# A change to a kernel

A Trainium2 kernel in Tile for eight cores. Each change is traced through the code before it is run; then its result is given, and at the end why.

## The inputs

From the reference program:

~~~python
D_MODEL = 2048
BATCH = 1
SEQ = 256
DEPTH = 2
N_EVEN = (DEPTH + 1) // 2
N_ODD = DEPTH // 2
RMS_EPS = 1e-6
HG_HEADS = 8
HG_KDIM = 128
HG_VDIM = D_MODEL // 2 // HG_HEADS
HG_CHUNK = 64
HG_K_TOTAL = HG_HEADS * HG_KDIM
HG_V_TOTAL = HG_HEADS * HG_VDIM
SB_HEADS = 8
SB_HEAD_DIM = D_MODEL // 2 // SB_HEADS
SB_BLOCK = 128
SB_TOTAL = SB_HEADS * SB_HEAD_DIM
AB_SIZES = (HG_K_TOTAL, HG_K_TOTAL, HG_V_TOTAL, HG_V_TOTAL, SB_TOTAL, SB_TOTAL, SB_TOTAL)
AB_IN_DIM = sum(AB_SIZES)
AB_SPLITS = tuple(int(v) for v in np.cumsum(AB_SIZES)[:-1])
MIX_WIDTH = HG_V_TOTAL + SB_TOTAL
POOL_WINDOWS = (2, 4, 8, 16)
N_POOL_GROUPS = len(POOL_WINDOWS)
POOL_GROUP = D_MODEL // N_POOL_GROUPS
FFN_HIDDEN = -(-8 * D_MODEL // (3 * 256)) * 256
kernel_name = 'hgrn2_stickbreak_pool_hybrid'
_drawn_inputs = setup_float32
def setup_float32(seed: int = 0) -> dict:
    key = jax.random.key(0)
    ks = jax.random.split(key, 14)
    f32 = jnp.float32
    nrm = lambda k, shape, fan_in: jax.random.normal(k, shape, f32) * (fan_in ** -0.5)
    return {
        'x': jax.random.normal(ks[0], (BATCH, SEQ, D_MODEL), f32),
        'mix_norm': 1.0 + 0.02 * jax.random.normal(ks[1], (DEPTH, D_MODEL), f32),
        'ffn_norm': 1.0 + 0.02 * jax.random.normal(ks[2], (DEPTH, D_MODEL), f32),
        'final_norm': 1.0 + 0.02 * jax.random.normal(ks[3], (D_MODEL,), f32),
        'ab_w_in': nrm(ks[4], (N_EVEN, D_MODEL, AB_IN_DIM), D_MODEL),
        'lb_logits': 0.1 * jax.random.normal(ks[5], (N_EVEN + 1, HG_K_TOTAL), f32),
        'hg_out_norm': 1.0 + 0.02 * jax.random.normal(ks[6], (N_EVEN, HG_VDIM), f32),
        'ab_w_out': nrm(ks[7], (N_EVEN, MIX_WIDTH, D_MODEL), MIX_WIDTH),
        'pool_w': nrm(ks[8], (N_ODD, N_POOL_GROUPS, POOL_GROUP, POOL_GROUP), POOL_GROUP),
        'pool_scale': 1.0 + 0.02 * jax.random.normal(ks[9], (N_ODD, D_MODEL), f32),
        'ffn_w_gate': nrm(ks[10], (DEPTH, D_MODEL, FFN_HIDDEN), D_MODEL),
        'ffn_w_up': nrm(ks[11], (DEPTH, D_MODEL, FFN_HIDDEN), D_MODEL),
        'ffn_w_down': nrm(ks[12], (DEPTH, FFN_HIDDEN, D_MODEL), FFN_HIDDEN),
    }
def setup_float32(seed=0):
    import zlib
    import numpy as np
    out = dict(_drawn_inputs(seed))
    spreads = {}
    factors = {'mix_norm': 2.741,
     'ffn_norm': 3.272,
     'final_norm': 2.939,
     'lb_logits': 8.0,
     'hg_out_norm': 6.301,
     'pool_scale': 4.78}
    for name, (base, spread) in spreads.items():
        noise = np.random.default_rng([zlib.crc32(name.encode()), seed]).standard_normal(out[name].shape)
        drawn = base * np.exp(spread * noise) if base else spread * noise
        out[name] = __import__('jax').numpy.asarray(drawn.astype(out[name].dtype))
    for name, factor in factors.items():
        out[name] = (out[name] * factor).astype(out[name].dtype)
    return out
def setup_inputs():
    return {k: jnp.asarray(v).astype(jnp.bfloat16) for k, v in setup_float32(0).items()}
~~~

## The kernel

This version passes the check below.

~~~python
import numpy as np
import ml_dtypes
import concourse.bass as bass
from concourse import mybir
BF = mybir.dt.bfloat16
F32 = mybir.dt.float32
U16 = mybir.dt.uint16
ALU = mybir.AluOpType
ACT = mybir.ActivationFunctionType
AX = mybir.AxisListType
D = 2048
EPS = 1e-6
FMIN = 2.75e-5
SYNC = mybir.DependencyInfo(mybir.DependencyClass.Sync, mybir.DependencyReason.DATA)
ALL8 = ("core_a", "core_b", "hbm")
def input_shard_spec():
    return {
        "ab_w_out": (None, None, ALL8),
        "ffn_norm": (None, ALL8),
        "final_norm": (ALL8,),
        "lb_logits": (None, ALL8),
        "pool_w": (None, ("core_a", "core_b"), None, "hbm"),
        "pool_scale": (None, ALL8),
        "ffn_w_gate": (None, None, ALL8),
        "ffn_w_up": (None, None, ALL8),
        "ffn_w_down": (None, ALL8, None),
        "ab_w_in": (None, None, ALL8),
    }
def _constants():
    i = np.arange(128)
    ident = np.eye(128, dtype=np.float32)
    band = np.zeros((4, 128, 3, 128), np.float32)
    for g, w in enumerate((2, 4, 8, 16)):
        d = i[None, :] - i[:, None]
        inw = (d >= 0) & (d < w)
        band[g, :, 0] = inw / np.minimum(i + 1, w)[None, :] - ident
        band[g, :, 1] = inw / w - ident
        band[g, :, 2] = (d + 128 < w) / w
    return band[:, :, 0].copy(), band[:, :, 1:].astype(ml_dtypes.bfloat16)
def kernel(tc, ins, outs):
    nc = tc.nc
    out = outs[0]
    band0_np, band_np = _constants()
    band0_d = nc.inline_tensor(band0_np, name="band0_d")
    band_d = nc.inline_tensor(band_np, name="band_d")
    import contextlib
    with contextlib.ExitStack() as es:
        cp = es.enter_context(tc.sbuf_pool(name="cp", bufs=1))
        tp = es.enter_context(tc.sbuf_pool(name="tp", bufs=2))
        pp = es.enter_context(tc.psum_pool(name="pp", bufs=8))
        early_stack = es.enter_context(contextlib.ExitStack())
        ep = early_stack.enter_context(tc.sbuf_pool(name="ep", bufs=1))
        w = ep.tile([128, 16, 896], BF, name="w")
        at = early_stack.enter_context(tc.sbuf_pool(name="at", bufs=2))
        def ps(shape, dt=F32):
            return pp.tile(shape, dt, name="ps", tag="ps")
        GROUPS = ((0, 128), (128, 192), (192, 256))
        KS = list(range(0, 16, 2)) + list(range(1, 16, 2))
        inflight = []
        def wload(out_, in_, after=(), depth=3):
            d = nc.sync.dma_start(out=out_, in_=in_)
            for o in ([inflight[-depth]] if len(inflight) >= depth else []) + list(after):
                tc.add_manual_dep(d.ins, o.ins.name,
                                  SYNC, reason="pace")
            inflight.append(d)
        x = ins["x"][0]
        cb = cp.tile([128, 256], BF, name="cb")
        ident, negm = cb[:, 0:128], cb[:, 128:256]
        nc.gpsimd.memset(ident, 1.0)
        nc.gpsimd.affine_select(out=ident, in_=ident, compare_op=ALU.is_equal, fill=0.0, base=0, pattern=[[1, 128]], channel_multiplier=-1)
        pid_v = nc.vector.partition_id()
        pid_a = nc.scalar.partition_id()
        pid_g = nc.gpsimd.partition_id()
        xs = [ep.tile([128, D], BF, name=f"xs{h}", tag=f"xs{h}") for h in range(2)]
        for i in range(2):
            nc.sync.dma_start(out=xs[0][:, 1024 * i:1024 * i + 1024], in_=x[0:128, 1024 * i:1024 * i + 1024])
        prm = ep.tile([16, 128], BF, name="prm")
        prm2 = ep.tile([8, 128], BF, name="prm2")
        nc.scalar.dma_start(out=prm[0:16, :], in_=ins["mix_norm"][0].rearrange("(a b) -> a b", b=128))
        nc.scalar.dma_start(out=prm2[0:4, :], in_=ins["ffn_norm"].rearrange("l (a b) -> (l a) b", b=128))
        nc.scalar.dma_start(out=prm2[4:6, :], in_=ins["lb_logits"][:, :])
        nc.scalar.dma_start(out=prm2[6:7, :], in_=ins["hg_out_norm"][:, :])
        nc.scalar.preload_act_table_set("natural_log_exp_and_others")
        wv = ins["ab_w_in"][0].rearrange("(k p) n -> p k n", p=128)
        for k in (0, 2, 4, 6, 8, 10, 12, 14, 15):
            e = k + (2 if k < 14 else 1)
            nc.sync.dma_start(out=w[:, k:e, :], in_=wv[:, k:e, :])
        nc.sync.dma_start(out=xs[1][:], in_=x[128:256, :])
        cf = cp.tile([128, 2, 128], F32, name="cf")
        nc.gpsimd.memset(negm, 0.0)
        nc.gpsimd.affine_select(out=negm, in_=negm, compare_op=ALU.is_gt, fill=-1e9, base=0, pattern=[[1, 128]], channel_multiplier=-1)
        nc.gpsimd.tensor_scalar(cf[:, 0], negm, -1.0, None, op0=ALU.max)
        nc.gpsimd.memset(cf[:, 1], -1.0)
        upper, nones = (cf[:, i] for i in range(2))
        hmask = cp.tile([128, 128], U16, name="hmask")
        xo = cp.tile([128, 2, 256], BF, name="xo")
        wo = cp.tile([128, 16, 256], BF, name="wo")
        def gu_pieces(l, tiles):
            return [(tiles[k // 2][:, k % 2, i, :], ins[n][l].rearrange("(k p) n -> p k n", p=128)[:, k, :])
                    for k in KS for i, n in enumerate(("ffn_w_gate", "ffn_w_up"))]
        def load(pieces, n, after=(), depth=4):
            for _ in range(min(n, len(pieces))):
                wload(*pieces.pop(0), after, depth=depth)
        def pack_lo(gul, k):
            nc.vector.tensor_copy(gul[1][:, k], gul[0][k // 2][:, k % 2, :, 640:704])
        def load_wd(l, t):
            v = ins["ffn_w_down"][l]
            for j in range(5):
                for n in range(0, 2048, 1024):
                    wload(t[j][:, n:n + 1024], v[128 * j:128 * j + 128, n:n + 1024], depth=4 if l else 3)
            for two in range(2):
                wload(t[5][64 * two:64 * two + 64, 0:1024], v[640:704, 1024 * two:1024 * two + 1024], depth=5)
            return t
        G1 = [cp.tile([128, 8, 264], BF, name=f"G1{h}") for h in range(2)]
        G2 = [cp.tile([128, 2080], BF, name=f"G2{h}") for h in range(2)]
        G4, G5, G7 = G1, G2, G1
        RS = [cp.tile([128, 2048], BF, name=f"RS{h}") for h in range(2)]
        PR = [cp.tile([128, 8, 128], BF, name=f"PR{h}") for h in range(2)]
        shared = [t[:] for t in G1 + G2 + RS + PR]
        with tc.collective(replica_groups=[list(range(8))], shared_outs=shared, sems=26) as cc:
            sems = iter(cc.sems)
            def send(dst, src):
                s = next(sems)
                n = cc.remote_dma_broadcast_einops(dst.bitcast(F32), src.bitcast(F32), remote_sem=s, repeat="R p f -> S p R f")
                cc.wait_inc(s, n, acquire=[dst])
            def scatter(dst, src):
                s = next(sems)
                n = cc.remote_dma_broadcast_einops(dst, src, remote_sem=s, rearrange="R p S f -> S p R f")
                cc.wait_inc(s, n, acquire=[dst])
            onesb = cp.tile([128, 128], BF, name="onesb")
            nc.vector.memset(onesb[:], 1.0)
            stg = [ep.tile([128, 8, 128], BF, name=f"stg{h}") for h in range(2)]
            atts = [ep.tile([128, 128], BF, name=f"atts{h}") for h in range(2)]
            pay1 = [ep.tile([128, 256], BF, name=f"pay1{h}") for h in range(2)]
            for h in range(2):
                nc.gpsimd.memset(stg[h][:], 0.0)
                nc.gpsimd.memset(atts[h][:], 0.0)
            khats = [ep.tile([128, 8, 128], BF, name=f"khat{h}") for h in range(2)]
            for h in range(2):
                nc.gpsimd.memset(khats[h][:], 0.0)
            pf = cp.tile([128, 32], F32, name="pf")
            sc = cp.tile([128, 16], F32, name="sc")
            mx, e0, e1, sm, lb, ob, nob, xmin, epsv, mhalf = (sc[:, i:i + 1] for i in range(10))
            nc.vector.memset(epsv, EPS)
            nc.vector.memset(mhalf, -0.5)
            def params0():
                pt = ps([128, 32], BF)
                nc.tensor.transpose(pt[:, 0:16], prm[:], ident[0:16, 0:16])
                nc.vector.tensor_copy(pf[:, 0:16], pt[:, 0:16])
            def params():
                nc.vector.scalar_tensor_tensor(hmask[:], negm, 0.0, ident, op0=ALU.is_ge, op1=ALU.add)
                pt = ps([128, 32], BF)
                nc.tensor.transpose(pt[:, 0:7], prm2[0:7, :], ident[0:7, 0:7])
                nc.vector.tensor_copy(pf[:, 16:23], pt[:, 0:7])
                nc.vector.tensor_tensor(mx, pf[:, 20:21], pf[:, 21:22], op=ALU.max)
                nc.vector.tensor_scalar(mx, mx, -1.0, None, op0=ALU.mult)
                nc.scalar.activation(e0, pf[:, 20:21], ACT.Exp, bias=mx)
                nc.scalar.activation(e1, pf[:, 21:22], ACT.Exp, bias=mx)
                nc.vector.tensor_tensor(sm, e0, e1, op=ALU.add)
                nc.vector.reciprocal(sm, sm)
                nc.vector.tensor_tensor(lb, e0, sm, op=ALU.mult)
                nc.vector.tensor_tensor(ob, e1, sm, op=ALU.mult)
                nc.vector.tensor_scalar(nob, ob, -1.0, None, op0=ALU.mult)
                nc.vector.tensor_scalar(xmin, lb, -1.0, FMIN, op0=ALU.mult, op1=ALU.add)
                nc.vector.tensor_scalar(xmin, xmin, 1.8e-35, None, op0=ALU.max)
                nc.scalar.activation(xmin, xmin, ACT.Ln)
            hgn = pf[:, 22:23]
            def rstd_of(ssq, name):
                ms = tp.tile([128, 1], F32, name="ms" + name, tag="ms")
                nc.vector.tensor_scalar(ms[:], ssq, 1.0 / D, EPS, op0=ALU.mult, op1=ALU.add)
                r = cp.tile([128, 1], F32, name="rstd" + name)
                nc.gpsimd.tensor_tensor(r[:], ms[:], mhalf, op=ALU.pow)
                return r
            hT = [ep.tile([128, 16, 128], BF, name=f"hT{h}") for h in range(2)]
            def rstd_x(h):
                sq = tp.tile([128, 3], F32, name="sqx")
                junk = tp.tile([128, 1024], BF, name="junk", tag="st")
                junk2 = tp.tile([128, 1024], BF, name="junk2", tag="act")
                for i in (1, 2):
                    cols = slice(512 * i + 512, 512 * i + 1024)
                    nc.vector.scalar_tensor_tensor(junk2[:, cols.start - 1024:cols.stop - 1024], xs[h][:, cols], 1.0, xs[h][:, cols], op0=ALU.mult, op1=ALU.mult, accum_out=sq[:, i:i + 1])
                    yield
                nc.scalar.activation(junk[:], xs[h][:, 0:1024], ACT.Square, accum_out=sq[:, 0:1])
                yield
                ss = tp.tile([128, 1], F32, name="ssx")
                nc.vector.tensor_reduce(ss[:], sq[:], axis=AX.X, op=ALU.add)
                r = tp.tile([128, 1], F32, name="rx")
                nc.scalar.activation(r[:], ss[:], ACT.Ln, scale=1.0 / D, bias=epsv)
                nc.scalar.activation(r[:], r[:], ACT.Exp, scale=-0.5)
                return r
            def transpose_x(h):
                pt = {}
                for c0, c1 in ((0, 6), (6, 10), (10, 16)):
                    pt[c0] = ps([128, 8, 128], BF)
                    for c in range(c0, c1):
                        nc.tensor.transpose(pt[c0][:, c - c0, :], xs[h][:, 128 * c:128 * c + 128], ident)
                def by_dve(c0, q):
                    nc.vector.tensor_tensor(hT[h][:, q:q + 3, :], pt[c0][:, q - c0:q - c0 + 3, :],
                                            pf[:, q:q + 3].unsqueeze(2).to_broadcast([128, 3, 128]), op=ALU.mult)
                by_dve(0, 0)
                by_dve(0, 3)
                for c in range(6, 10):
                    nc.scalar.activation(hT[h][:, c, :], pt[6][:, c - 6, :], ACT.Copy, scale=pf[:, c:c + 1])
                yield
                by_dve(10, 10)
                yield
                by_dve(10, 13)
            Rx = [ep.tile([128, 1, 128], F32, name=f"Rx{h}") for h in range(2)]
            def split_diag(dg, r):
                nc.vector.tensor_scalar(dg[:, 0], ident, r[:], None, op0=ALU.mult)
                nc.vector.scalar_tensor_tensor(dg[:, 1], ident, r[:], dg[:, 0], op0=ALU.mult, op1=ALU.subtract)
            def row_sums(p, dg):
                for i in range(2):
                    nc.tensor.matmul(p[:], onesb[:], dg[:, i], start=i == 0, stop=i == 1)
            def norm_x(h):
                r = yield from rstd_x(h)
                dg = tp.tile([128, 2, 128], BF, name="dg")
                split_diag(dg, r)
                yield
                pr = ps([128, 128])
                row_sums(pr, dg)
                nc.vector.tensor_copy(Rx[h][:, 0, :], pr[:])
            def warm(n):
                p = ps([128, 512])
                for _ in range(n):
                    nc.tensor.matmul(p[:, 0:128], onesb[:], onesb[:], start=True, stop=True)
            slot_v = [nc.vector.snap((pid_v * 7 + j) % 8) for j in range(7)]
            slot_a = [nc.scalar.snap((pid_a * 7 + j) % 8) for j in range(7)]
            marks = {}
            def evac_all(h, pj):
                done = []
                for j in (0, 4, 1, 5, 2, 6, 3):
                    p = pj[j // 4][:, j % 4, :].unsqueeze(1)
                    if j >= 4:
                        d = nc.scalar.copy(stg[h][:, bass.ds(slot_a[j], 1), :], p)
                    else:
                        d = nc.vector.tensor_copy(stg[h][:, bass.ds(slot_v[j], 1), :], p)
                    for o, e in done:
                        if o != (j >= 4):
                            tc.declare_no_dep(d.ins, e.ins, reason="different slots")
                    done.append((j >= 4, d))
                marks["evac"] = done[4][1]
                return [d for _, d in done[-2:]]
            def proj(h):
                pj = [ps([128, 4, 128]) for _ in range(2)]
                for k in range(16):
                    for j in range(7):
                        nc.tensor.matmul(pj[j // 4][:, j % 4, :], w[:, k, 128 * j:128 * j + 128], hT[h][:, k, :],
                                         start=k == 0 and j % 4 == 0, stop=k == 15 and j in (3, 6), skip_group_check=True)
                        if j == 3 or j == 6:
                            yield
                done = evac_all(h, pj)
                scatter(PR[h][:], stg[h][:])
                for d in done:
                    tc.add_manual_dep(cc.triggers[-1].ins, d.ins.name, SYNC, reason="both engines' slots")
            rslot_v = {s: nc.vector.snap((pid_v + 8 * s) // 7) for s in (1, 4, 5)}
            rslot_g = {s: nc.gpsimd.snap((pid_g + 8 * s) // 7) for s in (0, 2, 3, 6)}
            kkg = [ep.tile([128, 128], F32, name=f"kk{h}") for h in range(2)]
            gc = [ep.tile([128, 128], F32, name=f"gc{h}") for h in range(2)]
            iv = [ep.tile([128, 2, 128], BF, name=f"iv{h}") for h in range(2)]
            kbs = [ep.tile([128, 128], BF, name=f"kbs{h}") for h in range(2)]
            def flat(t):
                return t[:].rearrange("p r f -> p (r f)")
            def section(h, s, slots):
                return PR[h][:, bass.ds(slots[s], 1), :]
            def attention(h, side=iter(())):
                n = h + 1
                x3 = at.tile([128, 3, 128], BF, name="x3")
                qk = at.tile([128, 128], BF, name="qk")
                vt = at.tile([128, 2, 128], BF, name="vt")
                R = Rx[h]
                nc.vector.tensor_tensor(x3[:, 0:1, :], section(h, 1, rslot_v), R[:], op=ALU.mult)
                nc.vector.tensor_tensor(kbs[h][:].unsqueeze(1), section(h, 5, rslot_v), R[:], op=ALU.mult)
                nc.vector.tensor_scalar(x3[:, 0, :], x3[:, 0, :], xmin, None, op0=ALU.max)
                nc.vector.scalar_tensor_tensor(qk[:].unsqueeze(1), section(h, 4, rslot_v), 128.0 ** -0.5, R[:], op0=ALU.mult, op1=ALU.mult)
                for i, s in ((1, 0), (2, 3)):
                    nc.gpsimd.tensor_tensor(x3[:, i:i + 1, :], section(h, s, rslot_g), R[:], op=ALU.mult)
                nc.gpsimd.tensor_tensor(vt[:, 0:1, :], section(h, 2, rslot_g), R[:], op=ALU.mult)
                nc.gpsimd.tensor_tensor(vt[:, 1:2, :], section(h, 6, rslot_g), R[:], op=ALU.mult)
                sg = at.tile([128, 3, 128], F32, name="sg3")
                def sigmoid(i, step):
                    f, kw = ((ACT.Exp, dict(scale=-1.0)), (ACT.Ln, dict(bias=1.0)), (ACT.Exp, dict(scale=-1.0)))[step]
                    nc.scalar.activation(sg[:, i], (sg if step else x3)[:, i], f, **kw)
                sigmoid(0, 0)
                l1 = at.tile([128, 2, 128], F32, name="l1")
                nc.scalar.activation(l1[:, 0], sg[:, 0], ACT.Ln, scale=lb, bias=1.0)
                nc.scalar.activation(l1[:, 1], sg[:, 0], ACT.Ln, bias=1.0)
                nc.scalar.activation(sg[:, 0], l1[:, 1], ACT.Exp, scale=-1.0)
                pz = ps([128, 2, 128])
                for b in range(n):
                    nc.tensor.matmul(pz[:, b, :], kbs[b][:], qk[:], start=b == 0, stop=False)
                    if b == h:
                        nc.tensor.matmul(pz[:, b, :], ident, negm, start=False, stop=True)
                nc.vector.tensor_scalar(x3[:, 1:3, :], x3[:, 1:3, :], -80.0, None, op0=ALU.max)
                next(side, None)
                nc.gpsimd.tensor_copy(xo[:, h:h + 1, :], xs[h][:].rearrange("p (r f) -> p r f", r=8)[:, bass.ds(pid_g, 1), :])
                za = at.tile([128, 2, 128], F32, name="za")
                sigmoid(1, 0)
                nc.scalar.activation(za[:, 0:n], pz[:, 0:n], ACT.Abs)
                g = gc[h]
                nc.vector.tensor_tensor_scan(g[:], l1[:, 0], l1[:, 1], 0.0, op0=ALU.add, op1=ALU.subtract)
                yield
                pv = ps([128, 2, 128], BF)
                for i in range(2):
                    nc.tensor.transpose(pv[:, i, :], vt[:, i, :], ident)
                g3 = g[:].rearrange("p (b s) -> p b s", s=16)
                gm = at.tile([128, 8, 16], F32, name="gm")
                nc.vector.tensor_tensor(gm[:], g3, g3[:, :, 7:8].to_broadcast([128, 8, 16]), op=ALU.subtract)
                db = at.tile([128, 8, 8], F32, name="db")
                nc.vector.tensor_tensor(db[:], g3[:, :, 7:8].to_broadcast([128, 8, 8]),
                                        g3[:, :, 7].unsqueeze(1).to_broadcast([128, 8, 8]), op=ALU.subtract)
                kk = kkg[h]
                nc.vector.tensor_scalar(kk[:], sg[:, 0, :], nob, ob, op0=ALU.mult, op1=ALU.add)
                nc.vector.tensor_scalar(db[:], db[:], 0.0, None, op0=ALU.min)
                ek = at.tile([128, 128], F32, name="ek")
                nc.scalar.activation(ek[:], gm[:].rearrange("p b s -> p (b s)"), ACT.Exp, scale=-1.0)
                nc.vector.tensor_tensor(ek[:], ek[:], kk[:], op=ALU.mult)
                nc.vector.tensor_copy(iv[h][:], pv[:])
                nc.scalar.activation(za[:, 0:n], za[:, 0:n], ACT.Exp, scale=-1.0)
                nc.scalar.activation(db[:], db[:], ACT.Exp)
                sigmoid(1, 1)
                nc.scalar.activation(za[:, 0:n], za[:, 0:n], ACT.Ln, bias=1.0)
                sigmoid(1, 2)
                eq = at.tile([128, 128], F32, name="eq")
                nc.scalar.activation(eq[:], gm[:].rearrange("p b s -> p (b s)"), ACT.Exp)
                if h == 1:
                    eb = at.tile([128, 128], F32, name="eb", bufs=1)
                    nc.scalar.activation(eb[:], g[:], ACT.Exp)
                khat = khats[h]
                e3 = ek[:].rearrange("p (b s) -> p b s", s=16)
                def make_khat(*ids):
                    for i in ids:
                        e = nc.gpsimd if i < 5 else nc.vector
                        m = i + 1
                        e.tensor_tensor(khat[:, i, 0:16 * m].rearrange("p (b s) -> p b s", s=16), e3[:, 0:m],
                                        db[:, i, 0:m].unsqueeze(2).to_broadcast([128, m, 16]), op=ALU.mult)
                make_khat(0, 7, 1, 6, 2)
                spl = at.tile([128, 2, 128], F32, name="spl")
                nc.vector.scalar_tensor_tensor(spl[:, 0:n], pz[:, 0:n], 0.0, za[:, 0:n], op0=ALU.max, op1=ALU.add)
                make_khat(3, 4)
                qs = at.tile([128, 128], F32, name="qs")
                nc.vector.tensor_tensor(qs[:], sg[:, 1, :], x3[:, 1, :], op=ALU.mult)
                make_khat(5)
                qh = at.tile([128, 128], BF, name="qh")
                nc.vector.tensor_tensor(qh[:], eq[:], qs[:], op=ALU.mult)
                next(side, None)
                if h == 1:
                    qi = at.tile([128, 128], BF, name="qi", bufs=1)
                    nc.vector.tensor_tensor(qi[:], eb[:], qs[:], op=ALU.mult)
                yield
                for b in range(n):
                    nc.tensor.matmul(pz[:, b, :], upper, spl[:, b, :], start=False, stop=b == h, skip_group_check=True)
                    if b < h:
                        nc.tensor.matmul(pz[:, b, :], nones, spl[:, 1, :], start=False, stop=True, skip_group_check=True)
                wt = at.tile([128, 2, 128], BF, name="wt")
                nc.scalar.activation(wt[:, 0:n], pz[:, 0:n], ACT.Exp)
                yield
                pa = ps([128, 128])
                for i in range(8):
                    nc.tensor.matmul(pa[:, 16 * i:16 * i + 16], khat[:, i, :], qh[:, 16 * i:16 * i + 16], start=True, stop=True)
                nc.vector.copy_predicated(atts[h][:], hmask[:], pa[:])
                po = ps([128, 128])
                if h == 1:
                    pb = ps([128, 128])
                    nc.tensor.matmul(pb[:], ka[0][:], qi[:], start=True, stop=True)
                    ab = at.tile([128, 128], BF, name="ab", bufs=1)
                    nc.scalar.copy(ab[:], pb[:])
                for step in range(3):
                    sigmoid(2, step)
                yield
                pob = ps([128, 128])
                for b in range(n):
                    nc.tensor.matmul(pob[:], iv[b][:, 1, :], wt[:, b, :], start=b == 0, stop=b == h)
                yield
                if h == 1:
                    nc.tensor.matmul(po[:], iv[0][:, 0, :], ab[:], start=True, stop=False)
                nc.tensor.matmul(po[:], iv[h][:, 0, :], atts[h][:], start=h == 0, stop=True)
                sq = at.tile([128, 128], BF, name="sqo", bufs=1)
                nc.scalar.activation(sq[:], po[:], ACT.Square)
                marks["pob"] = nc.scalar.copy(pay1[h][:, 128:256], pob[:])
                send(flat(G1[h])[:, 0:1024].rearrange("p (r f) -> p r f", r=8), pay1[h][:, 128:256])
                gs = at.tile([128, 128], F32, name="gs", bufs=1)
                nc.vector.scalar_tensor_tensor(gs[:], x3[:, 2, :], hgn, sg[:, 2, :], op0=ALU.mult, op1=ALU.mult)
                og = at.tile([128, 128], F32, name="og", bufs=1)
                nc.vector.tensor_tensor(og[:], po[:], gs[:], op=ALU.mult)
                yield
                pss = ps([128, 128])
                nc.tensor.matmul(pss[:], onesb[:], sq[:], start=True, stop=True)
                lr = at.tile([128, 128], F32, name="lr", bufs=1)
                nc.scalar.activation(lr[:], pss[:], ACT.Ln, scale=1.0 / 128, bias=epsv)
                marks["lr"] = nc.scalar.activation(lr[:], lr[:], ACT.Exp, scale=-0.5)
                nc.vector.tensor_tensor(pay1[h][:, 0:128], og[:], lr[:], op=ALU.mult)
                send(flat(G1[h])[:, 1024:2048].rearrange("p (r f) -> p r f", r=8), pay1[h][:, 0:128])
                if h == 0:
                    ea = at.tile([128, 128], F32, name="ea", bufs=1)
                    nc.scalar.activation(ea[:], gc[0][:], ACT.Exp, scale=-1.0, bias=gc[0][:, 127:128])
                    nc.vector.tensor_tensor(ka[0][:], ea[:], kkg[0][:], op=ALU.mult)
            ka = [ep.tile([128, 128], BF, name="ka")]
            x1T = [cp.tile([128, 2, 128], BF, name=f"x1T{h}") for h in range(2)]
            def dmajor(mm, xT, gcol, G, pre=None):
                sq = tp.tile([128, 2, 128], BF, name="sqd")
                pay = tp.tile([128, 260], BF, name="pay")
                px = [ps([128, 128]) for _ in range(2)]
                for m in range(2):
                    if pre:
                        pre(px[m][:], m)
                        if m == 0:
                            yield
                    mm(px[m][:], m)
                    if m == 1:
                        nc.scalar.activation(sq[:, m], px[m][:], ACT.Square)
                    d = nc.vector.tensor_scalar(pay[:, 128 * m:128 * m + 128], px[m][:], pf[:, gcol + m:gcol + m + 1], None, op0=ALU.mult)
                    if m == 0:
                        marks["pay"] = d
                        send(G[:, 0:1024].rearrange("p (r f) -> p r f", r=8), pay[:, 0:128])
                        nc.scalar.activation(sq[:, m], px[m][:], ACT.Square)
                    yield
                pss = ps([128, 2])
                for m in range(2):
                    nc.tensor.matmul(pss[:, m:m + 1], sq[:, m, :], onesb[:, 0:1], start=True, stop=True)
                nc.vector.tensor_copy(pay[:, 256:260].bitcast(F32), pss[:])
                send(G[:, 1024:2080].rearrange("p (r f) -> p r f", r=8), pay[:, 128:260])
                for m in range(2):
                    nc.scalar.copy(xT[:, m], px[m][:])
            def gathered_rstd(G, name):
                ss = tp.tile([128, 1], F32, name="ssg")
                sums = (G[:].bitcast(F32)[:, :, 128:130] if len(G.shape) == 3 else
                        G[:, 1024:2080].bitcast(F32).rearrange("p (r f) -> p r f", r=8)[:, :, 64:66])
                nc.vector.tensor_reduce(ss[:], sums, axis=AX.XY, op=ALU.add)
                return rstd_of(ss[:], name)
            def outproj(h):
                def half(p, m, a):
                    for r in range(8):
                        nc.tensor.matmul(p, wo[:, 8 * a + r, 128 * m:128 * m + 128], flat(G1[h])[:, 1024 - 1024 * a + 128 * r:1152 - 1024 * a + 128 * r],
                                         start=False, stop=(r == 7 and a == 0))
                def pre(p, m):
                    nc.tensor.matmul(p, xo[:, h, 128 * m:128 * m + 128], ident, start=True, stop=False)
                    half(p, m, 1)
                yield from dmajor(lambda p, m: half(p, m, 0), x1T[h], 16, G2[h], pre)
            def ffn(l, h, G, gul, wd, stream=False, split=False):
                gu, lo = gul
                dg = tp.tile([128, 2, 128], BF, name="dg")
                def rstd():
                    split_diag(dg, gathered_rstd(G, f"f{l}{h}"))
                if not stream:
                    rstd()
                R = cp.tile([128, 1, 128], F32, name=f"R{l}{h}", tag=f"R{h}")
                act = tp.tile([128, 6, 128], BF, name="act")
                banks = {}
                def evac_gu(*units):
                    ts, sgs = {}, {}
                    for j in units:
                        pg_ = banks.pop(j)
                        t = ts[j] = tp.tile([128, 2, 128], BF, name="gut")
                        sg = sgs[j] = tp.tile([128, 128], BF, name="sg")
                        if j < 5:
                            nc.vector.tensor_tensor(t[:], pg_, R[:].to_broadcast([128, 2, 128]), op=ALU.mult)
                            nc.scalar.activation(sg[:], t[:, 0, :], ACT.Silu)
                        else:
                            nc.vector.tensor_tensor(t[:, 0, :], pg_[:, 0, :], R[:, 0, :], op=ALU.mult)
                            nc.scalar.activation(sg[64:128, :], t[0:64, 0, :], ACT.Silu)
                    for j in units:
                        t, sg = ts[j], sgs[j]
                        if j < 5:
                            nc.vector.tensor_tensor(act[:, j, :], sg[:], t[:, 1, :], op=ALU.mult)
                        else:
                            nc.vector.tensor_tensor(act[64:128, j, :], sg[64:128, :], t[64:128, 0, :], op=ALU.mult)
                            nc.vector.tensor_tensor(act[0:64, j, :], sg[64:128, :], t[64:128, 0, :], op=ALU.mult)
                def gu_mm(p, j, k, **kw):
                    rhs = G[:, 1024 + 132 * (k // 2):1152 + 132 * (k // 2)] if k % 2 else G[:, 64 * k:64 * k + 128]
                    if j == 10:
                        nc.tensor.matmul(p, lo[:, k].rearrange("p a b -> p (a b)"), rhs, **kw)
                    else:
                        nc.tensor.matmul(p, gu[k // 2][:, k % 2, j % 2, 128 * (j // 2):128 * (j // 2) + 128], rhs, **kw)
                def make_R():
                    pr = ps([128, 128])
                    row_sums(pr, dg)
                    nc.vector.tensor_copy(R[:, 0, :], pr[:])
                if stream:
                    pb = [ps([128, 4, 128]) for _ in range(3)]
                    for u, k in enumerate(KS[:14]):
                        for j in range(10):
                            gu_mm(pb[j // 4][:, j % 4, :], j, k, start=u == 0 and j % 4 == 0, stop=False, skip_group_check=True)
                        if u > 5:
                            gu_mm(pb[2][:, 2, :], 10, KS[u - 6], start=False, stop=False, skip_group_check=True)
                        pack_lo(gul, k)
                        if u == 9:
                            rstd()
                        if u == 11:
                            make_R()
                            pack_lo(gul, 13)
                            pack_lo(gul, 15)
                        yield
                    last = KS[14:]
                    for b in range(3):
                        hi = min(4 * b + 4, 11)
                        for j in range(4 * b, hi):
                            for k in last if j < 10 else KS[8:]:
                                gu_mm(pb[b][:, j % 4, :], j, k, start=False, stop=k == last[1] and j == hi - 1, skip_group_check=True)
                        yield
                        for u in range(2 * b, (hi + 1) // 2):
                            banks[u] = pb[b][:, 2 * u % 4:min(2 * u % 4 + 2, hi - 4 * b), :]
                        if b:
                            evac_gu(2 * b - 2, 2 * b - 1)
                    evac_gu(4, 5)
                else:
                    for n, j in enumerate((0, 1, 2, 5, 3, 4)):
                        pg_ = ps([128, 2, 128])
                        banks[j] = pg_[:]
                        for i in range(2 if j < 5 else 1):
                            for k in KS:
                                gu_mm(pg_[:, i, :], 2 * j + i, k, start=k == 0, stop=k == 15)
                            if n == 1 and i == 0:
                                make_R()
                                evac_gu(0)
                            if (i == 1 or j == 5) and n:
                                evac_gu(j)
                            yield
                st = tp.tile([128, 2048], BF, name="st")
                pd = [ps([128, 512]) for n in range(4)]
                def wdn(j, n):
                    p0 = 64 * (n // 2) if j == 5 else 0
                    c = 512 * (n % 2 if j == 5 else n)
                    return wd[j][p0:p0 + (64 if j == 5 else 128), c:c + 512]
                def leftover(n, **kw):
                    lo_p = 64 * (n // 2)
                    nc.tensor.matmul(pd[n][:], act[lo_p:lo_p + 64, 5, :], wdn(5, n), **kw)
                if split:
                    parts = [(c0, c1, a) for c0, c1 in GROUPS for a in (0, 4)]
                    pd += [ps([128, 512]) for _ in range(2)]
                    def down(i, js):
                        c0, c1, a = parts[i]
                        for j in js:
                            p0, p1 = (16 * a, 16 * a + 64) if j == 5 else (0, 128)
                            rhs = wd[j][p0:p1].rearrange("p (r f) -> p r f", f=256)[:, 0 if j == 5 else a:4 if j == 5 else a + 4, c0:c1]
                            nc.tensor.matmul(pd[i][:, 0:4 * (c1 - c0)], act[p0:p1, j, :], rhs, start=j == 5, stop=j == 4)
                    for i in (0, 2, 4, 1, 3, 5):
                        down(i, (5,))
                    for i in range(2):
                        down(i, range(4))
                        yield
                    nc.scalar.preload_act_table_set("natural_log_exp_and_others")
                    for i, (c0, c1, a) in enumerate(parts):
                        down(i, (4,) if i < 2 else range(5))
                        k = 4 * (c1 - c0)
                        o = 8 * c0 + a * (c1 - c0)
                        (nc.scalar.copy if i % 2 else nc.vector.tensor_copy)(st[:, o:o + k], pd[i][:, 0:k])
                        if i % 2:
                            sl = slice(8 * c0, 8 * c1)
                            scatter(RS[h][:, sl].rearrange("p (r f) -> p r f", r=8), st[:, sl].rearrange("p (r f) -> p r f", r=8))
                        if i:
                            yield
                    return
                if stream:
                    for j in range(5):
                        for n in range(4):
                            nc.tensor.matmul(pd[n][:], act[:, j, :], wdn(j, n), start=j == 0, stop=False)
                        yield
                    for n in (0, 2, 1, 3):
                        leftover(n, start=False, stop=True)
                else:
                    for n in (0, 2, 1, 3):
                        leftover(n, start=True, stop=False)
                    for n in range(2):
                        for j in range(4):
                            nc.tensor.matmul(pd[n][:], act[:, j, :], wdn(j, n), start=False, stop=False)
                        yield
                for n in range(4):
                    if n == 1:
                        yield
                    for j in range(4 if n < 2 else 0, 0 if stream else 5):
                        nc.tensor.matmul(pd[n][:], act[:, j, :], wdn(j, n), start=False, stop=j == 4)
                    if n % 2:
                        nc.scalar.copy(st[:, 512 * n:512 * n + 512], pd[n][:])
                    else:
                        nc.vector.tensor_copy(st[:, 512 * n:512 * n + 512], pd[n][:])
                    if n:
                        yield
                scatter(RS[h][:].rearrange("p (r f) -> p r f", r=8), st[:].rearrange("p (r f) -> p r f", r=8))
            def reduced(h, xT, grow, G, keep):
                px = [ps([128, 128]) for m in range(2)]
                for m in range(2):
                    nc.tensor.matmul(px[m][:], xT[:, m, :], ident, start=True, stop=False)
                rv = RS[h][:].rearrange("p (r f) -> p r f", r=8)
                s4 = tp.tile([128, 4, 256], BF, name="s4")
                nc.vector.tensor_tensor(s4[:, 0:2], rv[:, 0:2], rv[:, 2:4], op=ALU.add)
                nc.vector.tensor_tensor(s4[:, 2:4], rv[:, 4:6], rv[:, 6:8], op=ALU.add)
                terms = [s4[:, r] for r in range(4)]
                if h == 0:
                    nc.vector.tensor_tensor(s4[:, 0:2], s4[:, 0:2], s4[:, 2:4], op=ALU.add)
                    terms = terms[:2]
                yield
                for r, t in enumerate(terms):
                    for m in range(2):
                        nc.tensor.matmul(px[m][:], ident, t[:, 128 * m:128 * m + 128], start=False, stop=r == len(terms) - 1)
                pay = tp.tile([128, 260], BF, name="payt")
                j2 = tp.tile([128, 256], BF, name="j2")
                for m in range(2):
                    nc.scalar.activation(j2[:, 128 * m:128 * m + 128], px[m][:], ACT.Square, accum_out=pay[:, 256 + 2 * m:258 + 2 * m].bitcast(F32))
                    nc.vector.tensor_tensor(pay[:, 128 - 128 * m:256 - 128 * m], px[1 - m][:], grow[:, 128 - 128 * m:256 - 128 * m], op=ALU.mult)
                send(G[:, :, 0:260], pay[:])
                if keep is not None:
                    for m in range(2):
                        nc.scalar.copy(keep[:, 128 * m:128 * m + 128], px[m][:])
            def run(gen):
                for _ in gen:
                    pass
            def weave(main, side, at_, stop=None):
                at_ = list(at_)
                for u, _ in enumerate(main):
                    while at_ and at_[0] <= u + 1:
                        at_.pop(0)
                        next(side, None)
                    if u + 1 == stop:
                        break
                run(side)
            ET = mybir.EngineType
            engines = {ET.PE, ET.DVE, ET.Activation, ET.Pool, ET.SP}
            def script(order, **gens):
                for c in order:
                    next(gens[c], None)
            es.enter_context(tc.manual_schedule(engines=engines))
            warm(34)
            params0()
            run(transpose_x(0))
            n0, p0 = norm_x(0), proj(0)
            script('nnnn', n=n0)
            script('pppppppp', p=p0)
            params()
            script('pppppp', p=p0)
            run(n0)
            run(p0)
            wop = [(wo[:, a:b], ins["ab_w_out"][0].rearrange("(k p) n -> p k n", p=128)[:, a:b]) for a, b in ((0, 2), (2, 3), (3, 10), (10, 16))]
            load(wop, 2)
            gu0 = [cp.tile([128, 2, 2, 704], BF, name=f"gu0{c}", tag=f"gu0{c}") for c in range(8)]
            gup = gu_pieces(0, gu0)
            gu0 = gu0, cp.tile([128, 16, 2, 64], BF, name="gul0", tag="gul")
            load(gup, 1, depth=5)
            load(wop, 9, [marks["evac"]])
            load(gup, 8, depth=5)
            tx, n1 = transpose_x(1), norm_x(1)
            next(tx)
            a0, p1, o0 = attention(0, tx), proj(1), outproj(0)
            script("pppppppp" "a" "pp" "a" "pppppppp" "a" "a" "n" "p" "a" "a" "pp" "a", a=a0, p=p1, n=n1)
            run(a0)
            load(gup, 1, [marks["pob"]])
            load(gup, 4, [marks["lr"]])
            script("nn" "pppppp" "o" "ppp" "o", n=n1, p=p1, o=o0)
            load(gup, 2, [marks["pay"]])
            run(p1)
            load(gup, 40, [marks["evac"]], depth=5)
            script("no", n=n1, o=o0)
            wd0 = []
            a1, f0 = attention(1), ffn(0, 0, G2[0], gu0, wd0, stream=True)
            script("f" "o" "n" "fff" "a" "f" "a" "fff" "a" "f" "a" "f" "a" "a" "f" "a", a=a1, f=f0, n=n1, o=o0)
            run(a1)
            nc.scalar.preload_act_table_set("silu_and_others")
            early_stack.close()
            lp = es.enter_context(tc.sbuf_pool(name="lp", bufs=1, reuse_waits="tile"))
            wd0 += load_wd(0, [lp.tile([128, 2048 if j < 5 else 1024], BF, name=f"wd0{j}") for j in range(6)])
            band0 = cp.tile([128, 128], F32, name="band0")
            band = cp.tile([128, 2, 128], BF, name="band")
            pw = cp.tile([128, 4, 256], BF, name="pw")
            prow = cp.tile([128, 3, 256], BF, name="prow")
            row = cp.tile([128, 3, 256], BF, name="row")
            nc.vector.memset(row[:], 0.0)
            gu1 = [lp.tile([128, 2, 2, 704], BF, name=f"gu1{c}") for c in range(8)]
            gup = gu_pieces(1, gu1)
            load(gup, 6, depth=5)
            wload(pw[:], ins["pool_w"][0, 0].rearrange("(c p) n -> p c n", p=128), depth=6)
            load(gup, 32, depth=5)
            gu1 = gu1, cp.tile([128, 16, 2, 64], BF, name="gul1", tag="gul")
            x2 = [cp.tile([128, 256], BF, name=f"x2{h}") for h in range(2)]
            x3T = [cp.tile([128, 2, 128], BF, name=f"x3T{h}") for h in range(2)]
            xg = [cp.tile([128, 2, 256], BF, name=f"xg{h}") for h in range(2)]
            rs4 = [None, None]
            def poolmix(h):
                yield from reduced(h, x1T[h], prow[:, 0, :], G4[h], x2[h])
                if h == 0:
                    nc.vector.tensor_tensor(pw[:], pw[:], prow[:, 1:2, :].to_broadcast([128, 4, 256]), op=ALU.mult)
                yield
                rs4[h] = gathered_rstd(G4[h], f"p{h}")
                nc.vector.tensor_copy(xg[h][:], G4[h][:, bass.ds((pid_v // 2) * 2, 2), 0:256])
                bs = tp.tile([128, 2, 128], BF, name="bs")
                nc.vector.tensor_scalar(bs[:, 0, :], (band[:, 0, :] if h else band0[:]), rs4[h][:], None, op0=ALU.mult)
                if h == 1:
                    nc.vector.tensor_scalar(bs[:, 1, :], band[:, 1, :], rs4[0][:], None, op0=ALU.mult)
                yield
                pq_ = ps([128, 4, 128])
                for c in range(4):
                    sl = slice(128 * (c % 2), 128 * (c % 2) + 128)
                    nc.tensor.matmul(pq_[:, c, :], xg[h][:, c // 2, sl], bs[:, 0, :], start=True, stop=h == 0)
                    if h == 1:
                        nc.tensor.matmul(pq_[:, c, :], xg[0][:, c // 2, sl], bs[:, 1, :], start=False, stop=True)
                pl = tp.tile([128, 4, 128], BF, name="pl")
                for c in (0, 2):
                    nc.scalar.copy(pl[:, c:c + 2], pq_[:, c:c + 2])
                yield
                def mm(p, m):
                    nc.tensor.matmul(p, x2[h][:, 128 * m:128 * m + 128], ident, start=True, stop=False)
                    for c in range(4):
                        nc.tensor.matmul(p, pw[:, c, 128 * m:128 * m + 128], pl[:, c, :], start=False, stop=c == 3)
                yield from dmajor(mm, x3T[h], 18, G5[h])
            def finish(h):
                yield from reduced(h, x3T[h], prow[:, 2, :], G7[h], None)
                yield
                ot = tp.tile([128, 8, 256], BF, name="ot", tag="st")
                ov = out[0, 128 * h:128 * h + 128, :].rearrange("p (a b) -> p a b", a=8)
                rs = gathered_rstd(G7[h], f"o{h}")
                nc.vector.tensor_scalar(ot[:], G7[h][:, :, 0:256], rs[:], None, op0=ALU.mult)
                for q in (0, 4):
                    nc.sync.dma_start(out=ov[:, q:q + 4], in_=ot[:, q:q + 4])
            def finish_split(h):
                pay = tp.tile([128, 264], BF, name="payt")
                j2 = tp.tile([128, 256], BF, name="j2")
                G = [flat(G7[h])[:, 0:1024].rearrange("p (r f) -> p r f", r=8), flat(G7[h])[:, 1024:2112].rearrange("p (r f) -> p r f", r=8)]
                nc.gpsimd.memset(pay[:, 256:264], 0.0)
                px = [ps([128, c1 - c0]) for c0, c1 in GROUPS]
                for i, (c0, c1) in enumerate(GROUPS):
                    m, o = c0 // 128, c0 % 128
                    nc.tensor.matmul(px[i][:], x3T[h][:, m, :], ident[:, o:o + c1 - c0], start=True, stop=False)
                s2 = {}
                def pairs(i):
                    c0, c1 = GROUPS[i]
                    rv = RS[h][:, 8 * c0:8 * c1].rearrange("p (r f) -> p r f", r=8)
                    t = tp.tile([128, 2, 128], BF, name="s2")
                    nc.vector.tensor_tensor(t[:, :, 0:c1 - c0], rv[:, 0:2], rv[:, 2:4], op=ALU.add)
                    s2[i] = [rv[:, r] for r in range(4, 8)] + [t[:, r, 0:c1 - c0] for r in range(2)]
                def total(i):
                    c0, c1 = GROUPS[i]
                    for r, t in enumerate(s2[i]):
                        nc.tensor.matmul(px[i][:], ident, t, start=False, stop=r == 5)
                    nc.scalar.activation(j2[:, c0:c1], px[i][:], ACT.Square, accum_out=pay[:, 256 + 2 * i:258 + 2 * i].bitcast(F32))
                def scaled(i):
                    c0, c1 = GROUPS[i]
                    nc.vector.tensor_tensor(pay[:, c0:c1], px[i][:], prow[:, 2, c0:c1], op=ALU.mult)
                pairs(0)
                total(0)
                scaled(0)
                send(G[0], pay[:, 0:128])
                yield
                pairs(1)
                pairs(2)
                total(1)
                total(2)
                scaled(1)
                scaled(2)
                send(G[1], pay[:, 128:264])
                ot = tp.tile([128, 8, 256], BF, name="ot", tag="st")
                ov = out[0, 128 * h:128 * h + 128, :].rearrange("p (a b) -> p a b", a=8)
                ss = tp.tile([128, 1], F32, name="ssg")
                nc.vector.tensor_reduce(ss[:], G[1].bitcast(F32)[:, :, 64:67], axis=AX.XY, op=ALU.add)
                rs = tp.tile([128, 1], F32, name="rx")
                nc.scalar.activation(rs[:], ss[:], ACT.Ln, scale=1.0 / D, bias=epsv)
                nc.scalar.activation(rs[:], rs[:], ACT.Exp, scale=-0.5)
                for q in (0, 4):
                    for m in range(2):
                        nc.vector.tensor_scalar(ot[:, q:q + 4, 128 * m:128 * m + 128], G[m][:, q:q + 4, 0:128], rs[:], None, op0=ALU.mult)
                    nc.sync.dma_start(out=ov[:, q:q + 4], in_=ot[:, q:q + 4])
            o1 = outproj(1)
            script("fffoffoofo", f=f0, o=o1)
            f01 = ffn(0, 1, G2[1], gu0, wd0)
            script("fffgfgf", f=f0, g=f01)
            nc.gpsimd.dma_start(out=band0[:], in_=band0_d[bass.ds(pid_g // 2, 1), :, :].rearrange("o p b -> p (o b)"))
            nc.gpsimd.dma_start(out=band[:], in_=band_d[bass.ds(pid_g // 2, 1), :, :, :].rearrange("o p a b -> p (o a) b"))
            heads = row[0:128:32]
            nc.gpsimd.dma_start(out=heads[:, 0, :], in_=ins["mix_norm"][1:2, bass.ds(pid_g * 256, 256)].partition_broadcast(4))
            nc.gpsimd.dma_start(out=heads[:, 1, :], in_=ins["pool_scale"][0:1, :].partition_broadcast(4))
            nc.gpsimd.dma_start(out=heads[:, 2, :], in_=ins["final_norm"].rearrange("(a b) -> a b", a=1).partition_broadcast(4))
            run(f0)
            nc.vector.stream_shuffle(out=prow[:].bitcast(F32), in_=row[:].bitcast(F32), mask=[0] * 32)
            weave(f01, poolmix(0), (2, 5, 8, 10, 13, 13, 14))
            wd1 = load_wd(1, [cp.tile([128, 2048 if j < 5 else 1024], BF, name=f"wd1{j}", tag=f"gu0{j}") for j in range(6)])
            f10, f11 = ffn(1, 0, G5[0], gu1, wd1, stream=True), ffn(1, 1, G5[1], gu1, wd1, split=True)
            weave(f10, poolmix(1), (6, 7, 11, 15, 16, 17, 18), stop=18)
            script("fffgfg", f=f10, g=f11)
            run(f10)
            weave(f11, finish(0), (4, 7, 9))
            f1 = finish_split(1)
            next(f1)
            warm(10)
            run(f1)
~~~

## The check

Each version is built for the chip and then run in the instruction-level simulator with its race detector on. The run must end, and the outputs must be finite and agree with the reference within bounds. A version can fail by a data race, a semaphore race, a deadlock, NaN or inf, wrong values, a read of memory that it has not written, or a refusal by the build. The simulator fills memory that was never written with NaN and refuses most reads of bytes that still belong to an earlier tile. Tile gives a tile its slot at its first write; tiles of one tag take their slots in the order in which the code first writes them, while other ready work may be reordered; a deadlock over slots is found when the kernel is built.

## Change 1, to the kernel above

~~~diff
--- before.py
+++ after.py
@@ -500,8 +500,8 @@
                         yield
                         for u in range(2 * b, (hi + 1) // 2):
                             banks[u] = pb[b][:, 2 * u % 4:min(2 * u % 4 + 2, hi - 4 * b), :]
-                        if b:
-                            evac_gu(2 * b - 2, 2 * b - 1)
+                        if b != 1:
+                            evac_gu(b, b + 1)
                     evac_gu(4, 5)
                 else:
                     for n, j in enumerate((0, 1, 2, 5, 3, 4)):
~~~

### Trace

1. One hunk, in the `stream` branch of `ffn`, inside `for b in range(3)`. `if b: evac_gu(2 * b - 2, 2 * b - 1)` becomes `if b != 1: evac_gu(b, b + 1)`. It touches the keys of `banks`, the PSUM tiles `pb[0]` and `pb[1]`, the `tp` tags `gut`, `sg` and `act`, and the position of DVE and ACT instructions. No shape, semaphore or DMA line is edited.

2. Which units are evacuated? Before: b=0 none; b=1 units (0,1); b=2 units (2,3); then (4,5). After: b=0 units (0,1); b=1 none; b=2 units (2,3); then (4,5). Each unit still appears once, so no double `banks.pop(j)` and no unit of `act` left unwritten. The real change is that (0,1) moves one trip earlier.

3. Do the keys exist at the pop? At b=0, `hi = min(4, 11) = 4` and the loop is `range(0, 2)`, so `banks[0] = pb[0][:, 0:2, :]` and `banks[1] = pb[0][:, 2:4, :]` are set just before the call. At b=1, `hi = 8` sets 2 and 3, which stay until b=2, where `range(4, 6)` adds 4 and 5. No KeyError arises.

4. Is `pb[0]` complete at the earlier read? Units 0 and 1 need j = 0 to 3. The first 14 entries of `KS` are accumulated in the u loop; `last = KS[14:]` = (13, 15) is issued at b=0 for j = 0..3, with `stop` at j=3, k=15. These matmuls precede the call in code, so the DVE read depends on the final sums. The leftover j=10 lives in `pb[2]`, not read here.

5. Can the earlier read collide with the b=1 matmuls? They write `pb[1][:, j % 4, :]`, a separate tile of 4×128 fp32 = 2048 bytes, one whole bank. The Trainium skill's PSUM page says accesses by two engines to different banks run clean. DVE reads `pb[0]` while PE writes `pb[1]`, and no later matmul writes `pb[0]`'s tile.

6. Is `R` written? `rstd()` runs at u=9 and `make_R()` at u=11, where `nc.vector.tensor_copy(R[:, 0, :], pr[:])` fills all 128 columns. u=11 precedes b=0, so the read of `R` follows its write.

7. Do two-slot tags wrap into a cycle? `evac_gu(0,1)` takes two `gut` and two `sg`; all their readers are inside the same call. `evac_gu(2,3)` reuses the slots after those readers, in code order. `act` has two slots; its first write moves earlier, after `junk2` of `norm_x(1)`, which is finished by then, and before `f01`'s. The sequence of first writes per tag is the same.

8. Interleaving for `f0`: the earlier script holds 11 f steps (u = 0..10). In "fffoffoofo" the first three f give u = 11..13, then `o`, then f issues b=0's matmuls, and the next f issues the evacuation and b=1's matmuls. Formerly the evacuation followed "oo". So DVE and ACT now do units 0,1 before `outproj(1)`'s `pay` scaling and Square. Could that block? The evacuation waits for PE work of b=0, issued ahead of the later `o` matmuls, and for ACT's Silu, which waits only on `t`. Neither needs anything from the postponed `o` steps. No cycle.

9. Interleaving for `f10`: `weave` counts yield 15 for b=0. The evacuation lands between yields 15 and 16 instead of 16 and 17, so one `poolmix(1)` step comes after it. `poolmix` uses, among others, tags `s4`, `payt`, `j2`, `bs`, `pl`, `sqd`, `pay`; none of its tags is `gut`, `sg` or `act`. PSUM held by `pb[0]` is released sooner, not later. The stop at 18 still falls after the first down-projection yield.

10. Remote buffers: do peers overwrite something still read? The evacuation reads only local PSUM and `R`. The matmuls reading `G` keep their PE position, and the `scatter` into `RS` still follows all of `act`. Buffer reuse of `G2` as `G5` is ordered as before.

11. ACT tables: `silu_and_others` is preloaded after `run(a1)`, before this Silu; the steps moved behind it use Square and copy, so no result depends on the swap.

12. Weighing: the riskiest new access is DVE reading `pb[0]` one trip earlier; `for k in last` for j = 0..3 at b=0, issued before it, closes it. Values are unchanged, only order shifts. The forecast is a pass.

Verdict before the run: it passes the check (chance of passing: 95 in 100).

### Result

The version passed the check.

## Why change 1 passed

A near version deadlocked:

~~~text
concourse.bass_interp.DeadlockException: Deadlock detected!
Tile gut_1253 (needed by I-1255, InstTensorTensor from kernel.py::457) is waiting for a slot of tag 'gut' (without tag= or offset=, a tile's tag is its name) of pool 'tp' (bufs=2); all of that tag's slots are held by gut_1245, gut_1249.
Tile wd10_1638 (needed by I-1644, InstDMACopy from kernel.py::61) is waiting for a slot of tag 'gu00' of pool 'cp' (bufs=1); all of that tag's slots are held by gu00_422.
If the tiles on a line above must be live at the same time, raise bufs= for their tag or give some of them another tag.
[cut]
~~~

From that version to this one:

~~~diff
--- before.py
+++ after.py
@@ -502,5 +502,6 @@
                             banks[u] = pb[b][:, 2 * u % 4:min(2 * u % 4 + 2, hi - 4 * b), :]
                         if b != 1:
-                            evac_gu(*(range(2, 6) if b else range(2)))
+                            evac_gu(b, b + 1)
+                    evac_gu(4, 5)
                 else:
                     for n, j in enumerate((0, 1, 2, 5, 3, 4)):
~~~

The easiest place to break is the number of units in one `evac_gu` call. Its first loop writes a `gut` and an `sg` for every unit. Its second loop holds the last read of each, for units 0 to 4 `nc.vector.tensor_tensor(act[:, j, :], sg[:], t[:, 1, :], op=ALU.mult)`. Pool `tp` has `bufs=2`, so a call can open two units and no more.

`evac_gu(b, b + 1)` under `if b != 1` gives (0,1) at b=0 and (2,3) at b=2, then `evac_gu(4, 5)` follows. Each call ends with the reads that free its two slots. The keys exist too: trip b=0 fills `banks[0]` and `banks[1]` just before the call.

The near version passed `range(2, 6)`, four units, at b=2. The message says `gut_1253` waits while `gut_1245` and `gut_1249` hold both slots. These are likely units 4, 2 and 3. The reads that would free units 2 and 3 come after the first loop, behind unit 4's write under `tc.manual_schedule`, so no slot ever frees. The `wd10` wait on `gu00` is likely a consequence, since the remaining layer-0 matmuls are never reached. The slot rule comes from the message, the unit counts from the code.

On a chip. No chip run of this version is shown, and a pass in the simulator leaves that open.

The trace in hindsight. The trace was right for the right reason. Step 7 decided it: each call takes two `gut` and two `sg`, and "all their readers are inside the same call", so the next pair finds free slots. Steps 3 and 4 closed the other real risk, the keys and the completeness of `pb[0]` at b=0.

Step 11 is false in "the steps moved behind it use Square and copy". The postponed steps are the second and third of `outproj(1)` and one `poolmix(1)` step; on ACT they issue only Square. The copies into `xT` come in the later `dmajor` step, and `pl`'s copies come earlier. Its conclusion stands.

The pass settles the questions of step 8, a cycle from the new interleaving, and step 7, a wrap of the two-slot tags, for the build and the simulator.

To carry over. When a change regroups calls to a helper that writes a tile per unit in one loop and last reads them in a second loop, compare the units per call with the tag's `bufs`, and check that every unit's bank is complete and named before the earlier call.
